# A change to a kernel

A Trainium2 kernel in raw Bass. Each change is traced through the code before it is run; then its result is given, and at the end why.

## The inputs

From the reference program:

~~~python
D_MODEL = 1024
BATCH = 1
SEQ = 1024
DEPTH = 1
CTX_LEN = 256
GRID_W = 64
GLA_HEADS = 4
GLA_DK = 128
GLA_DV = 256
GLA_KW = GLA_HEADS * GLA_DK
GLA_VW = GLA_HEADS * GLA_DV
GATE_RANK = 16
GATE_NORM = 16.0
CHUNK = 64
ROPE_BASE = 10000.0
POOL_WINDOWS = (2, 4, 8, 16)
POOL_GROUPS = 4
POOL_W = D_MODEL
POOL_GW = POOL_W // POOL_GROUPS
EPS = 1e-6
IN_SPLITS = (GLA_KW, GLA_KW, GLA_VW, GLA_VW, GATE_RANK, GATE_RANK, POOL_W, POOL_W, D_MODEL, D_MODEL)
D_IN = 2 * GLA_KW + 2 * GLA_VW + 2 * GATE_RANK + 2 * POOL_W + 2 * D_MODEL
HEAD_DIM = 64
N_HEADS = D_MODEL // HEAD_DIM
N_FOX_HEADS = N_HEADS // 2
N_SB_HEADS = N_HEADS - N_FOX_HEADS
FOX_WIDTH = N_FOX_HEADS * HEAD_DIM
SB_WIDTH = N_SB_HEADS * HEAD_DIM
MIX_WIDTH = FOX_WIDTH + SB_WIDTH
IN_COLS = 3 * FOX_WIDTH + N_FOX_HEADS + 3 * SB_WIDTH
D_FF = ((8 * D_MODEL // 3 + 127) // 128) * 128
CONV_WIDTH = 3
BLOCK_Q = 128
_drawn_inputs = setup_inputs
def setup_inputs(seed=0):
    out = dict(first_inputs(seed))
    for name, value in second_inputs(seed + 1).items():
        if name != "x":
            out[name + "_2"] = value
    return out
def setup_inputs(seed=0):
    import zlib
    import numpy as np
    out = dict(_drawn_inputs(seed))
    spreads = {}
    factors = {'b_mod': 3.776, 'conv_b_2': 5.013}
    for name, (base, spread) in spreads.items():
        noise = np.random.default_rng([zlib.crc32(name.encode()), seed]).standard_normal(out[name].shape)
        drawn = base * np.exp(spread * noise) if base else spread * noise
        out[name] = __import__('jax').numpy.asarray(drawn.astype(out[name].dtype))
    for name, factor in factors.items():
        out[name] = (out[name] * factor).astype(out[name].dtype)
    return out
~~~

## The kernel

This version passes the check below. Parts that the changes do not touch are left out, as marked.

~~~python
import numpy as np
import concourse.bass as bass
from concourse import mybir
F32 = mybir.dt.float32
F32R = mybir.dt.float32r
BF16 = mybir.dt.bfloat16
U8 = mybir.dt.uint8
U16 = mybir.dt.uint16
ALU = mybir.AluOpType
ACT = mybir.ActivationFunctionType
AX = mybir.AxisListType
P = 128
D = 1024
KT = D // P
T = 1024
TT = T // P
TC = 256
NB = 512
EPS = 1e-6
HEADS, DK, DV = 4, 128, 256
RANK = 16
GATE_NORM = 16.0
GRID_W = 64
CH = 128
# ... lines 25 to 33 left out
HD = 64
S_HEADS = 8
# ... lines 36 to 59 left out
GLA_JOBS = 10
# ... lines 61 to 71 left out
        self.known, self.at, self.n, self.loop, self.sems = known, {}, {}, {}, {}
# ... lines 73 to 76 left out
    def mark(self, engine, name, ins, turn=None):
        ins.then_inc(self.sems[engine], 1)
        self.n[engine] += 1
        key = (engine, name) if turn is None else (engine, name, turn)
        assert key not in self.at, key
        self.at[key] = (self.n[engine], self.loop.get(engine))
        return ins
    def value(self, engine, name, turn=None):
# ... lines 85 to 88 left out
        if (engine, name) not in table:
# ... lines 90 to 94 left out
        before, per = self.known.get(loop, (0, 1))
        return before + (n - before) + turn * per
    def wait(self, eng, engine, name, turn=None):
        if type(turn) is int and turn < 0:
            return
        eng.wait_ge(self.sems[engine], self.value(engine, name, turn))
    def wait_last(self, eng, engine, names, turn=None):
        self.wait(eng, engine, max(names, key=lambda name: self.value(engine, name, 0)), turn)
# ... lines 103 to 107 left out
        self.before = self.n[engine]
        self.before_settled = self.n[engine, "settled"]
    def leave(self, engine, turns):
        per = self.n[engine] - self.before
        self.at[self.loop[engine]] = (self.before, per)
# ... lines 113 to 115 left out
def program(nc, a, out, known):
    base = (nc.sbuf_base + 511) // 512 * 512
    KB = 1024
    END = 229344 - base
    def sb(name, off, shape, dt=F32):
        return nc.alloc_sbuf_tensor_at(name, shape, dt, offset=base + off)[tuple(slice(None) for _ in shape)]
# ... lines 122 to 128 left out
    ident = sb("ident", C0 + 1152, [P, P])
    ones = sb("ones", C0 + 1664, [P, P])
# ... lines 131 to 136 left out
    epsc = sb("epsc", C0 + 4128, [P, 1])
# ... lines 138 to 144 left out
    G = [nc.alloc_psum_tensor(f"G{s}", [P, 2 * NB], F32)[:, :] for s in range(2)]
    S2 = nc.alloc_psum_tensor("S2", [P, 2 * NB], F32)[:, :]
    U2 = nc.alloc_psum_tensor("U2", [P, 2 * NB], F32)[:, :]
    U = [U2[:, 0:NB], U2[:, NB:2 * NB]]
    def scratch(name, shape):
        return nc.dram_tensor(name, shape, F32, kind="Internal").ap()
# ... lines 151 to 153 left out
    o_d, x2_d = scratch("o_d", (KT, P, T)), scratch("x2_d", (KT, P, T))
    sem = nc.alloc_semaphore
    w_landed = [sem("w_landed0"), sem("w_landed1")]
    w_hi_made, w_ready, gemm_done = sem("w_hi_made"), sem("w_ready"), sem("gemm_done")
    S = Steps(known)
    S.start(nc, ("pe", "act", "dve", "pool"))
    engines = {"pe": nc.tensor, "act": nc.scalar, "dve": nc.vector, "pool": nc.gpsimd}
    def passes(slot, mov, tiles, dst, n_cols=T, late=None):
        return products((w_hi[:, slot], w_lo[:, slot]), mov, tiles, dst, n_cols, late)
    def products(weights, mov, tiles, dst, n_cols, late=None):
        (whi, wlo), (hi, lo) = weights, mov
# ... lines 165 to 180 left out
    def load_w(j, slot, src, kt=KT, first=False):
# ... lines 182 to 188 left out
        dst, src = w_hi[:, slot, 0:kt, :], w_raw[:, slot, 0:kt, :]
# ... lines 190 to 213 left out
    def take(name, shape, dt=F32, size=None):
        nonlocal o
        n = int(np.prod(shape[1:])) * {F32: 4, F32R: 4, BF16: 2, U8: 1}[dt]
        step = 512 if n >= 4096 else 32
        at = o = (o + step - 1) // step * step
        o = (o + n + 31) // 32 * 32
        assert o <= END, (name, o, END)
        return sb(name, at, shape, dt)
# ... lines 222 to 274 left out
    SLOTS = len(pre_w)
    ALL_PRE = PRE_JOBS + [("lr", 0)]
# ... lines 277 to 284 left out
        at = GLA_JOBS * (n - 1) if n < 5 else GLA_JOBS * ((n - 5) // 2) + 2 + (n - 5) % 2
# ... lines 286 to 289 left out
        src, kt = pre_src(*ALL_PRE[j])
# ... lines 291 to 296 left out
        hi, raw = pre_w[j % SLOTS][0][:, 0:kt, :], pre_raw[j % SLOTS][:, 0:kt, :]
# ... lines 298 to 309 left out
        (hi, lo), raw = (t[:, 0:kt, :] for t in pre_w[j % SLOTS]), pre_raw[j % SLOTS][:, 0:kt, :]
# ... lines 311 to 334 left out
    HALF = KT // 2
    def turned_into(q):
        return U[0] if q == 5 else G[1][:, NB:2 * NB]
    with nc.Block() as block:
# ... lines 339 to 528 left out
            def square(k):
                act.wait_ge(x_landed[k], 16)
                if k in (1, 2):
                    S.wait(act, "dve", "ctx squares added")
                elif k:
                    S.wait(act, "dve", ("squares added", k - 2))
                S.mark("act", ("squares", k), act.activation(sq[:, k % 2, :] if k else acc, xT[:, k, :], ACT.Square))
# ... lines 536 to 662 left out
            def do(name, ins):
                S.mark("dve", name, ins)
                S.wait(v, "dve", name)
# ... lines 666 to 674 left out
            def add_squares(k):
                S.wait(v, "act", ("squares", k))
                if k > 1:
                    S.wait(v, "dve", ("squares added", k - 1))
                S.mark("dve", ("squares added", k), v.tensor_tensor(acc, acc, sq[:, k % 2, :], ALU.add))
# ... lines 680 to 813 left out
        L = [take("sums_f", [P, T + 8]), take("sums_b", [P, T + 8])]
        vT = take("vT", [P, T])
        V = take("V", [P, TT, DV])
        E = [take("exps0", [P, T]), take("exps1", [P, T])]
        X = [take(f"scaled{i}", [P, T]) for i in range(4)]
# ... lines 819 to 826 left out
        PAIRS = len(LEVELS) + 2
# ... lines 828 to 890 left out
        def _(pe):
# ... lines 892 to 1012 left out
            for k in range(KT):
                S.wait(pe, "dve", ("b lo", k))
                for w, mov in ((w_hi, H[0]), (w_hi, H[1]), (w_lo, H[0])):
                    for n in range(2):
                        cols = slice(n * NB, (n + 1) * NB)
# ... lines 1018 to 1022 left out
        def _(act):
# ... lines 1024 to 1034 left out
            def swap():
                for q in range(4):
                    src = q ^ 1
# ... lines 1038 to 1064 left out
            def exps(h, w):
                for e in range(2):
# ... lines 1067 to 1070 left out
                    src = L[0][:, 0:T] if w == PAIRS - 1 and e == 0 else E[e]
# ... lines 1072 to 1084 left out
            def gate(h, i):
                dst = (raw, sw)[i % 2]
# ... lines 1087 to 1166 left out
        def _(v):
            def me(name, h):
                S.wait(v, "dve", name, h)
# ... lines 1170 to 1183 left out
            def sums(h):
# ... lines 1185 to 1206 left out
            def exponents(h, w):
# ... lines 1208 to 1212 left out
                _, kl, kr = block_view(E[0], s)
                _, ql, qr = block_view(E[1], s)
# ... lines 1215 to 1302 left out
        a_landed, x2_stored = sem("a_landed"), sem("x2_stored")
# ... lines 1304 to 1320 left out
        def low_parts(j0, first, pairs, kt=KT):
# ... lines 1322 to 1373 left out
        def _(sp):
# ... lines 1375 to 1383 left out
        def _(g):
# ... lines 1385 to 1388 left out
        def _(pe):
# ... lines 1390 to 1398 left out
        def _(act):
# ... lines 1400 to 1416 left out
            for k in range(KT):
# ... lines 1418 to 1420 left out
                act.dma_start(x2_d[k], X2[:, k, :]).then_inc(x2_stored, 16)
# ... lines 1422 to 1425 left out
        def _(v):
            def do(name, ins):
                S.mark("dve", name, ins)
                return name
            def me(name, turn=None):
                S.wait(v, "dve", name, turn)
            for k in range(KT):
# ... lines 1433 to 1435 left out
                S.wait(v, "act", "a hi", k)
# ... lines 1437 to 1439 left out
            with v.Fori(0, KT // 2) as i:
                for m in range(2):
# ... lines 1442 to 1448 left out
                    S.wait(v, "act", f"mix hi {m}", i)
# ... lines 1450 to 1453 left out
            for k in range(KT):
# ... lines 1455 to 1458 left out
                S.wait(v, "act", "out square", k)
                S.mark("dve", "out sum", v.tensor_tensor(bs[:, 0, :] if end else S2, S2, bs[:, 0, :], ALU.add), k)
                S.wait(v, "act", "out scaled square", k)
                S.mark("dve", "out scaled sum", v.tensor_tensor(bs[:, 1, :] if end else U2, U2, bs[:, 1, :], ALU.add), k)
                S.wait(v, "act", "out hi", k)
                S.wait(v, "dve", "out job", k)
                S.mark("dve", "out lo", v.scalar_tensor_tensor(A[1][:, k, :], X2[:, k, :], gains[:, k:k + 1], A[0][:, k, :].bitcast(F32), ALU.mult, ALU.subtract), k)
        o = 0
        ROUNDS = 2 * HEADS
# ... lines 1468 to 1501 stand in the diff
        E = [G[1], U2]
        X = "sf"
        def tile_of(g):
            return X[g // TILES % 2], g % TILES // TT, g % TT
        def out_row(r):
            return r // 2 + (HEADS if X[r % 2] == "s" else 0)
        GROUP_AT, n_groups = {}, 0
# ... lines 1509 to 1512 left out
        ROUND_GROUPS = n_groups // ROUNDS
        def last_group(g):
            return GROUP_AT[g][-1][0] if g >= 0 else -1
        PIECE_AT = {n: [n] for n in range(6)} | {6: [6, 7]} | {n: [n + 1] for n in range(7, 14)} | {14: [15, 16], 15: [17]}
        EVAC_AT = [{3: 0, 6: 1, 8: 2, 11: 3, at: 4} for at in (14, 13)]
        def stream(s):
            q, n = divmod(s + SHIFT, TILES)
            return q + 1, n
        U_AT, U_FREE = {}, []
        def use_u(key, free):
# ... lines 1523 to 1539 stand in the diff
            for n in range(2):
                mm = nc.tensor.matmul(dst[n], ones, src[:, n * NB:(n + 1) * NB], start=True, stop=True)
# ... lines 1542 to 1544 left out
        def blocks_of(bank, w):
            return bank[:, 0:w * P].rearrange("p (b t) -> p b t", t=P)
        def own_rows(hh):
# ... lines 1548 to 1553 stand in the diff
        def _(sp):
            load_w(J_FL, J_FL % 2, slab(w_in2, 0))
            for j in range(J_ATT, J_OUT2):
                load_w(j, j % 2, slab(w_in2, j - J_ATT + 1))
            load_pair(J_OUT2, a["w_out_2"], 0)
            sp.wait_ge(gemm_done, J_OUT2)
# ... lines 1560 to 1568 stand in the diff
            for j in (J_FL, J_ATT, J_ATT + 1):
                split(j, j % 2, j // 2 + 1)
            for j in range(J_ATT + 2, J_OUT2 + 2):
                S.wait(g, "act", "w high", j)
                g.tensor_tensor(w_lo[:, j % 2], w_raw[:, j % 2], w_hi[:, j % 2].bitcast(F32), ALU.subtract).then_inc(w_ready, 1)
            g.sem_inc(w_hi_made, J_OUT2 - J_ATT)
            for k in EARLY_TILES:
                g.wait_ge(o_landed[k], 16)
                S.mark("pool", "heads hi", g.tensor_tensor(chunks(A[0][:, k, :]), chunks(A[1][:, k, :].bitcast(F32)), ones.unsqueeze(1).to_broadcast([P, TT, P]), ALU.mult), k)
                S.wait(g, "pool", "heads hi", k)
# ... lines 1579 to 1581 left out
        def _(pe):
# ... lines 1583 to 1585 left out
            S.wait(pe, "dve", "out lo", FL_FIRST - 1)
            def forget_logits(tiles):
                for t in tiles:
                    if t == KT - 1:
                        S.wait(pe, "dve", "out lo", KT - 1)
# ... lines 1591 to 1602 left out
            S.wait(pe, "dve", "out lo", KT - 2)
            forget_logits(range(FL_FIRST, KT)).then_inc(gemm_done, 1)
# ... lines 1605 to 1607 left out
            def piece(q, p):
                h, part = divmod(p, 3)
# ... lines 1610 to 1618 left out
                cols = slice(half * NB, half * NB + NB)
                for k in (range(0, 3), range(3, 6), range(6, 8))[part]:
                    for w, m, first, last in ((w_hi, A[0], k == 0, False), (w_hi, A[1], False, False), (w_lo, A[0], False, k == KT - 1)):
                        mm = pe.matmul(bank, w[:, j % 2, k, :], m[:, k, cols], start=first, stop=last)
                if part == 2 and half == 0:
# ... lines 1624 to 1639 stand in the diff
                t = slice(tt * P, (tt + 1) * P)
                for b in range((w + NB - 1) // NB):
                    cols = slice(b * NB, min(w, (b + 1) * NB))
                    pe.matmul(z[:, cols], Qh[hh][:, t], Ks[hh][:, cols], start=True, stop=False)
# ... lines 1644 to 1688 stand in the diff
                    scores(s + 2)
                if q == 0 and n == 0:
                    rstd_spread("rstd12", S2, bs[:, 0, :])
                if q == 0 and n == 3:
# ... lines 1693 to 1710 stand in the diff
                    for t in EARLY_TILES:
                        S.wait(pe, "pool", "heads lo", t)
                    S.wait(pe, "dve", "first", STEPS - 1)
# ... lines 1714 to 1718 left out
            def late(k, tiles, first, last):
                for t in tiles:
                    for w, m in ((w_hi, A[0]), (w_hi, A[1]), (w_lo, A[0])):
                        for n in range(2):
                            mm = pe.matmul(G[0][:, n * NB:(n + 1) * NB], w[:, (J_OUT2 + k) % 2, t, :], m[:, t, n * NB:(n + 1) * NB],
# ... lines 1724 to 1736 stand in the diff
                early(k)
                S.wait(pe, "dve", "out2 late", k - 1)
                late(k, range(HEADS), True, True).then_inc(gemm_done, 1)
        @block.scalar
        def _(act):
            S.wait(act, "pe", "out summed")
            S.mark("act", "root1", act.activation(ss[:, 0, :], G[1][:, 0:TT], ACT.Sqrt, scale=1.0 / D, bias=epsc))
            S.wait(act, "dve", "mean2")
            S.mark("act", "root2", act.activation(ss[:, 1, :], ssp[:, 0, :], ACT.Sqrt, scale=1.0 / D, bias=epsc))
            def rstd_copied(name, dst, bank):
# ... lines 1747 to 1755 stand in the diff
            S.wait(act, "act", "f abs")
# ... lines 1757 to 1763 stand in the diff
                S.mark("act", "w high", act.activation(w_hi[:, j % 2], w_raw[:, j % 2], ACT.Copy), j)
            def q_high(q, hh):
                Qh = SETS[q % 2][0]
                if hh == 0:
                    S.wait(act, "dve", "evac", 6 * q + 1)
                    S.wait(act, "pe", "z", TILES * (q - 1) - 1)
                act.activation(Qh[hh][other_rows(hh), :], qt[own_rows(hh), :], ACT.Copy)
                S.mark("act", f"q high {hh}", act.activation(Qh[hh][own_rows(hh), :], qt[own_rows(hh), :], ACT.Copy), q)
            def k_high(q):
                Ks = SETS[q % 2][2]
                S.wait(act, "dve", "evac", 6 * q + 3)
# ... lines 1775 to 1791 stand in the diff
                S.wait(act, "dve", "first", g - 2)
                S.mark("act", "not", act.activation(nots[g % 2][:, 0:w], Z[g % 2][:, 0:w], ACT.Sigmoid, scale=-1.0), g)
            def taken(g):
                w = (g % TT + 1) * P
                S.wait(act, "pe", "turned", last_group(g - 2))
                S.mark("act", "taken", act.activation(pr[g % 2][:, 0:w], Z[g % 2][:, 0:w], ACT.Sigmoid), g)
            def probs(g):
# ... lines 1799 to 1818 stand in the diff
                q, n = stream(s)
# ... lines 1820 to 1834 stand in the diff
                    if n == 11:
                        k_high(q)
# ... lines 1837 to 1839 left out
                if s == -1:
                    S.wait(act, "dve", "forget sums")
                    act.dma_start(nf_d, fwork[0:S_HEADS, :]).then_inc(nf_stored, 16)
                r, m = divmod(s, TILES)
                if 0 <= s < STEPS:
                    if X[r % 2] == "s" and m == 4:
                        if r == 0:
                            act.wait_ge(nf_stored, 16)
                        S.wait(act, "dve", "first", s - m - TT - 1)
                        act.dma_start(fsum[0], nf_d[r:r + 1, :].to_broadcast([P, T])).then_inc(nf_landed[0], 16)
# ... lines 1850 to 1869 stand in the diff
            S.mark("act", "fox spread", act.activation(gs[:, 0, :], U2, ACT.Copy))
            for k in range(KT):
                S.wait(act, "dve", "out2 job", k)
                S.wait(act, "dve", "out2 sum", k - 1)
# ... lines 1874 to 1876 left out
        def _(v):
            def do(name, ins, turn=None):
                S.mark("dve", name, ins, turn)
                return name
            def me(name, turn=None):
                S.wait(v, "dve", name, turn)
# ... lines 1883 to 1891 left out
            do("rstd12", v.tensor_tensor(ss[:, 1, :], ss[:, 1, :], ss[:, 0, :], ALU.mult))
            me("rstd12")
            def diagonals(name, dst, rstd):
                do(f"{name} diagonals", v.tensor_tensor(dst.rearrange("p (t c) -> p t c", c=P), ident.unsqueeze(1).to_broadcast([P, TT, P]),
                                                        rstd.unsqueeze(2).to_broadcast([P, TT, P]), ALU.mult))
            diagonals("rstd12", bs[:, 0, :], ss[:, 1, :])
# ... lines 1898 to 1904 stand in the diff
            for n in range(2):
                for hh in range(2):
                    other = other_rows(hh)
                    v.tensor_scalar(SETS[n][1][hh][other, :], SC[other, :], 0.0, None, ALU.mult)
            def evac(q, h):
                m, half = divmod(h, 2)
                if m == 0:
                    S.wait(v, "pe", "v turned", 2 * q - 1)
                elif m == 1:
                    S.wait(v, "act", "q high 1", q)
                    me("q low", q)
                else:
                    S.wait(v, "act", "k high", q)
# ... lines 1918 to 1921 left out
                    v.wait_ge(gemm_done, J_ATT + 3 * q + m + 1)
                cols = slice(half * NB, half * NB + NB)
# ... lines 1924 to 1930 stand in the diff
                    own = own_rows(hh)
                    ins = v.tensor_tensor(Ql[hh][own, :], qt[own, :], Qh[hh][own, :].bitcast(F32), ALU.subtract)
                do("q low", ins, q)
            def k_low(q):
                Ks = SETS[q % 2][2]
                S.wait(v, "act", "k high", q)
# ... lines 1937 to 1953 stand in the diff
                    if g % TILES:
# ... lines 1955 to 1977 stand in the diff
            def normed(k):
                do("x2 normed", v.scalar_tensor_tensor(X2[:, k, :], X2[:, k, :], par[:, R0["f1"] + k:R0["f1"] + k + 1], R1, ALU.mult, ALU.mult), k)
            for s in range(-TILES - SHIFT, STEPS + 1):
                q, n = stream(s)
                if n == 0 and 1 <= q <= ROUNDS:
# ... lines 1983 to 1992 stand in the diff
                    if n == 12:
                        k_low(q)
                if s == -TILES:
                    S.wait(v, "act", "f ln")
                    do("forget logs", v.scalar_tensor_tensor(g8, g8, 0.0, l8, ALU.min, ALU.subtract))
                    me("forget logs")
# ... lines 1999 to 2009 stand in the diff
            me("heads rstd")
            for x, name in enumerate(("sb", "fox")):
                diagonals(name, bs[:, x, :], ss[:, x, :])
            S.wait(v, "act", "sb spread")
# ... lines 2014 to 2016 left out
            for k in range(KT):
# ... lines 2018 to 2033 left out
                S.wait(v, "act", "out2 square", k)
                do("out2 sum", v.tensor_tensor(S2, S2, bs[:, 1, :], ALU.add), k)
                me("out2 sum", k)
                S.wait(v, "act", "out2 hi", k)
# ... lines 2038 to 2052 left out
        rows_landed, fin_landed = [sem(f"down_rows_landed{f}") for f in ROWS], sem("final_row_landed")
        PAIRS = [S2, U2, G[1]]
# ... lines 2055 to 2065 left out
        def _(sp):
# ... lines 2067 to 2094 left out
        def _(g_):
# ... lines 2096 to 2112 left out
        def _(pe):
# ... lines 2114 to 2164 left out
            def rows(t, fs, ns=(0, 1)):
# ... lines 2166 to 2172 left out
            def turned(t):
# ... lines 2174 to 2207 left out
        def _(act):
# ... lines 2209 to 2273 left out
        def _(v):
            def do(name, ins):
                S.mark("dve", name, ins)
                return name
# ... lines 2278 to 2350 left out
        def _(act):
# ... lines 2352 to 2354 left out
def slabs(w, cols, r0=0, kt=KT):
    return np.stack([w[r0:r0 + kt * P, c:c + P].reshape(kt, P, P).transpose(1, 0, 2) for c in cols])
def layout(inputs):
    one = {n: np.asarray(v) for n, v in inputs.items()}
    one |= {n: v[0] for n, v in one.items() if n not in ("c_ctx", "final_norm_g", "final_norm_g_2")}
    rows = [one[n].reshape(-1, P) for n in ("c", "c_ctx", "norm_g", "b_mod", "b_gate_f", "b_gate_b", "gla_norm_g", "pool_scale",
# ... lines 2361 to 2392 left out
    half = np.array([1, 2, 4, 8])[:, None]
# ... lines 2394 to 2407 left out
def kernel(**inputs):
# ... lines 2409 to 2416 left out
    _, steps = write_down({})
    nc, _ = write_down(steps)
    return run(nc, [arrays], core_ids=[0]).results[0]["out"]
~~~

## The check

Each version is built for the chip and then run in the instruction-level simulator with its race detector on. The run must end, and the outputs must be finite and agree with the reference within bounds. A version can fail by a data race, a semaphore race, a deadlock, NaN or inf, wrong values, a read of memory that it has not written, or a refusal by the build. The simulator fills memory that was never written with NaN and refuses most reads of bytes that still belong to an earlier tile.

## Change 1, to the kernel above

~~~diff
--- before.py
+++ after.py
@@ -1468,34 +1468,37 @@
         TILES, STEPS, SHIFT = 2 * TT, 2 * TT * 2 * HEADS, 2
         def heads_set(n):
             return [take(f"q_hi{n}{h}", [P, T], F32R) for h in range(2)], [take(f"q_lo{n}{h}", [P, T], F32R) for h in range(2)], \
-                [take(f"k_parts{n}{h}", [P, T], F32R) for h in range(2)], take(f"att_v{n}", [P, TT, P])
+                [take(f"k_parts{n}{h}", [P, T], F32R) for h in range(2)]
         odd = heads_set(1)
-        R1 = take("rstd1", [P, T])
-        ON = take("att_out", [P, TT, P])
+        VP = take("att_v_parts", [P, 2, TT, P], F32R)
         OT = take("att_outT", [P, T])
-        SC = take("rstd12", [P, T])
-        pT = [take(f"probsT{n}", [P, 4, P]) for n in range(2)]
+        SQ = take("head_squares", [P, T])
+        p_at = o
+        pT = [take(f"probsT_{n}", [P, TT, 2 * P], F32R) for n in ("hi", "lo")]
+        R1s, glog, fwork = sb("rstd1", p_at, [P, T]), sb("forget_logits", p_at + 4 * KB, [P, T]), sb("forget_work", p_at + 12 * KB, [P, T])
         fsum = [take(f"forget_sums{n}", [P, T]) for n in range(2)]
-        fwork = take("forget_work", [P, T])
         assert o <= 64 * KB, o
         o = W0 + 64 * KB
+        SC = take("rstd12", [P, T])
+        SETS = [heads_set(0), odd]
         qt = take("projected", [P, T])
-        SETS = [heads_set(0), odd]
         assert o <= W0 + 96 * KB, o
         o = W0 + 96 * KB
         pr = [take("probs0", [P, T]), take("probs1", [P, T])]
         nots = [take("not_taken", [P, T]), fsum[1]]
         left = take("left_over", [P, T + 8])
-        dump = take("squares_made", [P, P])
+        sqt = take("squares_made", [P, NB])
+        R1 = nots[0]
         rs = take("row_sums", [P, TILES])
         mn = take("row_mins", [P, 2, 1])
-        ssp = take("square_sums", [P, ROUNDS, TT])
+        ssp = take("square_sums", [P, 1, TT])
         ss = take("heads_rstd", [P, 2, TT])
         w_in2 = a["w_in_2"]
         o_stored, o_landed = [sem(f"heads_out_stored{k}") for k in range(KT)], [sem(f"heads_out_landed{k}") for k in range(KT)]
         nf_stored, nf_landed, out_stored = sem("forget_sums_stored"), [sem("forget_sums_landed0"), sem("forget_sums_landed1")], [sem("out_stored0"), sem("out_stored1")]
         x2_landed = sem("x2_landed")
-        nf_d = scratch("forget_sums", (S_HEADS, T))
+        nf_d, r1_d = scratch("forget_sums", (S_HEADS, T)), scratch("rstd1_d", (P, T))
+        r1_stored, r1_landed = sem("rstd1_stored"), sem("rstd1_landed")
         Z = [S2, G[1]]
         J, V = G[0][:, 0:NB], G[0][:, NB:2 * NB]
         FIRST_BANKS = [U[0], U[1], J, V, J, V]
@@ -1523,17 +1526,8 @@
             U_AT[key] = len(U_FREE)
             U_FREE.append(free)
         for s in range(-SHIFT, STEPS):
-            q, n = stream(s)
-            if n == 0 and q <= ROUNDS:
-                for half in range(2):
-                    use_u(("v", 2 * (q - 1) + half), ("act", "v copied", 2 * (q - 1) + half))
-            if s > TILES and s % TILES == 2:
-                for half in range(2):
-                    use_u(("o", 2 * (s // TILES - 1) + half), ("act", "outT", 2 * (s // TILES - 1) + half))
             for c, _, _ in GROUP_AT.get(s, ()):
-                use_u(("p", c), ("act", "p copied", c))
-        for half in range(2):
-            use_u(("o", 2 * ROUNDS - 2 + half), ("act", "outT", 2 * ROUNDS - 2 + half))
+                use_u(("p", c), ("dve", "p low", c))
         def bank_of_u(key):
             return U[U_AT[key] % 2]
         def over_features(dst, src):
@@ -1548,6 +1542,13 @@
             return slice(HD * hh, HD * hh + HD)
         def other_rows(hh):
             return own_rows(1 - hh)
+        def out_at(j):
+            x, hh, t0 = tile_of(4 * j)
+            return x, hh, slice(t0 * P, t0 * P + NB)
+        def opens_squares(j):
+            return j // 4 < 2 and out_at(j)[1] == 0
+        def head_values(half):
+            return Z[half][:, NB:T].rearrange("p (k h d) -> p h k d", k=4, h=2)
         LATE = HEADS - 1
         EARLY_TILES = [4, 5, 6, 0, 1, 2, 7]
         @block.sync
@@ -1560,9 +1561,12 @@
             for k in EARLY_TILES:
                 sp.wait_ge(o_stored[k], 16)
                 sp.dma_start(A[1][:, k, :].bitcast(F32), o_d[k]).then_inc(o_landed[k], 16)
-            S.wait(sp, "pe", "values", ROUND_GROUPS * (ROUNDS - 1) - 1)
+            S.wait(sp, "pe", "v turned", 2 * ROUNDS - 1)
             for k in range(KT):
                 sp.dma_start(X2[:, k, :], x2_d[k]).then_inc(x2_landed, 16)
+            sp.wait_ge(r1_stored, 16)
+            S.wait(sp, "dve", "first", TILES * (ROUNDS - 1) - 1)
+            sp.dma_start(R1, r1_d).then_inc(r1_landed, 16)
             loads_of_8(J_OUT2, a["w_out_2"], first=1)
         @block.gpsimd
         def _(g):
@@ -1624,16 +1628,20 @@
                     S.mark("pe", "half", mm, 6 * q + h)
                 elif part == 2:
                     mm.then_inc(gemm_done, 1)
-            def scores(g):
-                x, hh, tt = tile_of(g)
-                r = g // TILES
-                (Qh, Ql, Ks, _), z, w = SETS[r % 2], Z[g % 2], (tt + 1) * P
+            def scored(g):
                 if g < 2:
                     S.wait(pe, "act", ("rstd12 copied", "rstd1 copied")[g], 1)
                 elif tile_of(g - 2)[0] == "f":
                     S.wait(pe, "dve", "first", g - 2)
                 else:
                     S.wait(pe, "act", "taken", g - 2)
+            def scores(g):
+                x, hh, tt = tile_of(g)
+                r = g // TILES
+                (Qh, Ql, Ks), z, w = SETS[r % 2], Z[g % 2], (tt + 1) * P
+                scored(g)
+                if g % TILES in (4, 5):
+                    S.wait(pe, "dve", "v low", 2 * r + g % TILES - 4)
                 if g % TILES == 0:
                     S.wait(pe, "act", "k high", r)
                     S.wait(pe, "dve", "k low", r)
@@ -1644,45 +1652,41 @@
                     pe.matmul(z[:, cols], Ql[hh][:, t], Ks[hh][:, cols], start=False, stop=tt // 4 != b)
                 S.mark("pe", "z", pe.matmul(z[:, tt * P:w], identb, maskb[:, "fs".index(x), :], start=False, stop=True), g)
             def turned(g):
-                S.wait(pe, "act" if tile_of(g)[0] == "f" else "dve", "made", g)
+                S.wait(pe, "dve", "made", g)
                 for c, b0, n in GROUP_AT[g]:
-                    S.wait(pe, *U_FREE[U_AT["p", c] - 2])
+                    if U_AT["p", c] >= 2:
+                        S.wait(pe, *U_FREE[U_AT["p", c] - 2])
                     bank = bank_of_u(("p", c))
                     for b in range(n):
                         mm = pe.transpose(bank[:, b * P:(b + 1) * P], pr[g % 2][:, (b0 + b) * P:(b0 + b + 1) * P], ident)
                     S.mark("pe", "turned", mm, c)
-            def values(g):
+            def values(i):
+                g = 2 * i + 1
                 _, hh, tt = tile_of(g)
-                r, at = g // TILES, g % 4 * HD
-                v = SETS[r % 2][3]
-                if g == 0:
+                r, at = g // TILES, i % 2 * 2 * P
+                if i == 0:
                     S.wait(pe, "dve", "evac", 5)
-                elif g % 4 == 0:
-                    S.wait(pe, "dve", "out", g // 4 - 1)
-                if g % TILES == 0:
-                    S.wait(pe, "act", "v copied", 2 * r + 1)
-                for c, b0, n in GROUP_AT[g]:
-                    S.wait(pe, "act", "p copied", c)
-                    for b in range(n):
-                        mm = pe.matmul(V[:, at:at + HD], pT[c % 2][:, b, :], v[:, b0 + b, own_rows(hh)], start=b0 + b == 0, stop=b0 + b == tt)
-                    S.mark("pe", "values", mm, c)
+                elif i % 2 == 0:
+                    S.wait(pe, "dve", "out", i // 2 - 1)
+                if i % TT == 0:
+                    S.wait(pe, "dve", "v low", 2 * r + 1)
+                order = [(b, n) for b in range(tt) for n in range(2)]
+                order = order[:-1] + [(tt, 0), (tt, 1)] + order[-1:]
+                arrived = -1
+                for b, n in order:
+                    if b // 4 > arrived:
+                        arrived = b // 4
+                        S.wait(pe, "dve", "p low", GROUP_AT[g][arrived][0])
+                    c0 = P if b == tt else 0
+                    mm = pe.matmul(V[:, at + c0:at + 2 * P], VP[:, hh, b, :], pT[n][:, b, c0:2 * P], start=(b, n) == (0, 0), stop=(b, n) == order[-1])
+                S.mark("pe", "values", mm, i)
             def v_turned(r):
                 for half in range(2):
                     S.wait(pe, "dve", "evac", 6 * r + 4 + half)
-                    u = U_AT["v", 2 * r + half]
-                    if u >= 2:
-                        S.wait(pe, *U_FREE[u - 2])
+                    scored(TILES * r + half)
                     for b in range(4):
-                        mm = pe.transpose(U[u % 2][:, b * P:(b + 1) * P], qt[:, (4 * half + b) * P:(4 * half + b + 1) * P], ident)
+                        mm = pe.transpose(Z[half][:, NB + b * P:NB + (b + 1) * P], qt[:, (4 * half + b) * P:(4 * half + b + 1) * P], ident)
                     S.mark("pe", "v turned", mm, 2 * r + half)
-            def out_turned(r):
-                S.wait(pe, "dve", "out", 4 * r + 3)
-                for half in range(2):
-                    u = U_AT["o", 2 * r + half]
-                    S.wait(pe, *U_FREE[u - 2])
-                    for b in range(4):
-                        mm = pe.transpose(U[u % 2][:, b * P:(b + 1) * P], ON[:, 4 * half + b, :], ident)
-                    S.mark("pe", "out turned", mm, 2 * r + half)
             for s in range(-TILES - SHIFT, STEPS):
                 q, n = stream(s)
                 if 0 <= s + 2 < STEPS:
@@ -1693,18 +1697,16 @@
                     rstd_spread("rstd1", G[1], bs[:, 1, :])
                 if q < ROUNDS:
                     piece(q, PIECE_AT[n][0])
-                if s >= 1:
-                    values(s - 1)
-                if n == 0 and 1 <= q <= ROUNDS:
-                    v_turned(q - 1)
-                if s > TILES and s % TILES == 2:
-                    out_turned(s // TILES - 1)
+                if s >= 2 and s % 2 == 0:
+                    values(s // 2 - 1)
+                if 0 <= s < STEPS and s % TILES == 0:
+                    v_turned(s // TILES)
                 if s >= 0:
                     turned(s)
                 if q < ROUNDS:
                     for p in PIECE_AT[n][1:]:
                         piece(q, p)
-            values(STEPS - 1)
+            values(STEPS // 2 - 1)
             def early(k):
                 pe.wait_ge(w_ready, J_OUT2 + k + 1)
                 if k == 0:
@@ -1724,13 +1726,16 @@
                                            start=first and t == 0 and w is w_hi and m is A[0], stop=last and t == LATE and w is w_lo)
                 return mm
             early(0)
-            out_turned(ROUNDS - 1)
+            S.wait(pe, "dve", "squares added", STEPS // 4 - 1)
+            for x in range(2):
+                for t in range(TT):
+                    mm = pe.matmul(S2[:, x * TT + t:x * TT + t + 1], SQ[own_rows(x), t * P:(t + 1) * P], ones[own_rows(x), 0:1], start=True, stop=True)
+            S.mark("pe", "heads summed", mm)
             late(0, range(LATE), True, False)
             S.wait(pe, "dve", "sb diagonals")
             S.mark("pe", "sb spread", over_features(halves_of(S2), bs[:, 0, :]))
             S.wait(pe, "dve", "heads lo", LATE)
             late(0, [LATE], False, True).then_inc(gemm_done, 1)
-            S.wait(pe, "act", "outT", 2 * ROUNDS - 1)
             S.wait(pe, "dve", "fox diagonals")
             S.mark("pe", "fox spread", over_features(U, bs[:, 1, :]))
             for k in range(1, KT):
@@ -1747,9 +1752,10 @@
                 S.wait(act, "pe", f"{name} spread")
                 for n in range(2):
                     S.mark("act", f"{name} copied", act.activation(dst[:, n * NB:(n + 1) * NB], bank[:, n * NB:(n + 1) * NB], ACT.Copy), n)
+            act.wait_ge(x2_stored, 16 * KT)
             rstd_copied("rstd12", SC, S2)
             S.wait(act, "dve", "f projected")
-            g8, l8 = ON.rearrange("p t d -> p (t d)")[0:S_HEADS, :], OT[0:S_HEADS, :]
+            g8, l8 = glog[0:S_HEADS, :], OT[0:S_HEADS, :]
             S.mark("act", "f logit", act.activation(g8, l8, ACT.Identity, bias=fbias[0:S_HEADS, :]))
             S.wait(act, "act", "f logit")
             S.mark("act", "f abs", act.activation(l8, g8, ACT.Abs))
@@ -1757,7 +1763,9 @@
             S.mark("act", "f exp", act.activation(l8, l8, ACT.Exp, scale=-1.0))
             S.wait(act, "act", "f exp")
             S.mark("act", "f ln", act.activation(l8, l8, ACT.Ln, bias=1.0))
-            rstd_copied("rstd1", R1, G[1])
+            rstd_copied("rstd1", R1s, G[1])
+            S.wait(act, "act", "rstd1 copied", 1)
+            act.dma_start(r1_d, R1s).then_inc(r1_stored, 16)
             def w_high(j):
                 act.wait_ge(w_landed[j % 2], 16 * (j // 2 + 1 - J_GLA // 2))
                 act.wait_ge(gemm_done, j - 1)
@@ -1775,17 +1783,19 @@
                 for hh in range(2):
                     ins = act.activation(Ks[hh][own_rows(hh), :], qt[own_rows(hh), :], ACT.Copy)
                 S.mark("act", "k high", ins, q)
-            def v_copied(r):
-                v = SETS[r % 2][3]
-                S.wait(act, "pe", "values", ROUND_GROUPS * (r - 1) - 1)
+            def v_high(r):
+                S.wait(act, "pe", "values", TT * r - 1)
                 for half in range(2):
                     S.wait(act, "pe", "v turned", 2 * r + half)
-                    S.mark("act", "v copied", act.activation(v[:, 4 * half:4 * half + 4, :], blocks_of(bank_of_u(("v", 2 * r + half)), 4), ACT.Copy), 2 * r + half)
-            def probs_copied(g):
-                for c, _, n in GROUP_AT[g]:
+                    S.mark("act", "v high", act.activation(VP[:, :, 4 * half:4 * half + 4, 0:HD], head_values(half), ACT.Copy), 2 * r + half)
+            def p_high(g):
+                cols = slice(g % 2 * P, g % 2 * P + P)
+                S.wait(act, "pe", "values", g // 2 - 1)
+                if g == 0:
+                    act.wait_ge(r1_stored, 16)
+                for c, b0, n in GROUP_AT[g]:
                     S.wait(act, "pe", "turned", c)
-                    S.wait(act, "pe", "values", c - 2)
-                    S.mark("act", "p copied", act.activation(pT[c % 2][:, 0:n, :], blocks_of(bank_of_u(("p", c)), n), ACT.Copy), c)
+                    S.mark("act", "p high", act.activation(pT[0][:, b0:b0 + n, cols], blocks_of(bank_of_u(("p", c)), n), ACT.Copy), c)
             def not_taken(g):
                 w = (g % TT + 1) * P
                 S.wait(act, "pe", "z", g)
@@ -1799,20 +1809,28 @@
                 p = pr[g % 2][:, 0:(g % TT + 1) * P]
                 S.wait(act, "dve", "first", g)
                 n = g % TILES
-                S.mark("act", "made", act.activation(p, p, ACT.Exp, scale=-1.0, bias=mn[:, g % 2, :], accum_out=rs[:, n:n + 1]), g)
-            def squares(r, part):
-                S.wait(act, "dve", "out", 4 * r + 3)
-                for t in range(4 * part, 4 * part + 4):
-                    if (r, t) != (0, 0):
-                        S.wait(act, "act", "square", TT * r + t - 1)
-                    S.mark("act", "square", act.activation(dump, ON[:, t, :], ACT.Square, accum_out=ssp[:, r, t:t + 1]), TT * r + t)
+                S.mark("act", "exp", act.activation(p, p, ACT.Exp, scale=-1.0, bias=mn[:, g % 2, :], accum_out=rs[:, n:n + 1]), g)
+            def out_half(j):
+                _, hh, cols = out_at(j)
+                S.wait(act, "pe", "values", 2 * j + 1)
+                if j % 4 == 0 and j:
+                    act.wait_ge(o_stored[out_row(j // 4 - 1)], 16)
+                S.mark("act", "out half", act.activation(OT[own_rows(hh), cols], V[other_rows(hh), :], ACT.Copy), j)
+            def square(j):
+                x, hh, cols = out_at(j)
+                rows = own_rows("sf".index(x))
+                S.wait(act, "dve", "out", j)
+                if opens_squares(j):
+                    dst = SQ[rows, cols]
+                else:
+                    dst = sqt[rows, :]
+                    S.wait(act, "dve", "squares added", max((i for i in range(j) if not opens_squares(i)), default=-1))
+                S.mark("act", "square", act.activation(dst, OT[own_rows(hh), cols], ACT.Square), j)
             def outT(r):
                 gain = par[:, R0["fg"] + out_row(r):R0["fg"] + out_row(r) + 1] if X[r % 2] == "f" else par[:, R0["sg"] + r // 2:R0["sg"] + r // 2 + 1]
-                if r >= 1:
-                    act.wait_ge(o_stored[out_row(r - 1)], 16)
-                for half in range(2):
-                    S.wait(act, "pe", "out turned", 2 * r + half)
-                    S.mark("act", "outT", act.activation(OT[:, half * NB:(half + 1) * NB], bank_of_u(("o", 2 * r + half)), ACT.Identity, scale=gain), 2 * r + half)
+                S.wait(act, "act", "square", 4 * r + 3)
+                S.mark("act", "outT", act.activation(OT, OT, ACT.Identity, scale=gain), r)
+                S.wait(act, "act", "outT", r)
             def heads_high(k, src):
                 S.mark("act", "heads hi", act.activation(A[0][:, k, :], src, ACT.Copy), k)
             for s in range(-TILES - SHIFT, STEPS + 1):
@@ -1820,15 +1838,19 @@
                 nxt = s + 1
                 if 0 <= nxt < STEPS and tile_of(nxt)[0] == "s":
                     not_taken(nxt)
+                if s >= 5 and s % 4 == 1:
+                    out_half(s // 4 - 1)
                 if s >= 1:
-                    probs_copied(s - 1)
+                    p_high(s - 1)
+                if s >= 1 and s % TILES == 1:
+                    v_high(s // TILES)
+                if s >= 6 and s % 4 == 2:
+                    square(s // 4 - 1)
                 if 0 <= nxt < STEPS:
                     if tile_of(nxt)[0] == "s":
                         taken(nxt)
                     else:
                         probs(nxt)
-                if n == 0 and 1 <= q <= ROUNDS:
-                    v_copied(q - 1)
                 if q < ROUNDS:
                     if n in (6, 7):
                         q_high(q, n - 6)
@@ -1850,20 +1872,15 @@
                     if X[r % 2] == "f" and m == 1:
                         S.wait(act, "dve", "first", s - m - 1)
                         act.dma_start(fsum[1], nf_d[r:r + 1, :].to_broadcast([P, T])).then_inc(nf_landed[1], 16)
-                    if r and m in (2, 3):
-                        if m == 2:
-                            outT(r - 1)
-                            for half in range(2):
-                                S.wait(act, "act", "outT", 2 * r - 2 + half)
-                            act.dma_start(o_d[out_row(r - 1)], OT).then_inc(o_stored[out_row(r - 1)], 16)
-                        squares(r - 1, m - 2)
-            for part in range(2):
-                squares(ROUNDS - 1, part)
+                    if r and m == 2:
+                        outT(r - 1)
+                        act.dma_start(o_d[out_row(r - 1)], OT).then_inc(o_stored[out_row(r - 1)], 16)
+            out_half(STEPS // 4 - 1)
+            square(STEPS // 4 - 1)
             outT(ROUNDS - 1)
-            S.wait(act, "act", "outT", 2 * ROUNDS - 1)
             heads_high(LATE, OT)
-            S.wait(act, "dve", "heads squares")
-            S.mark("act", "heads root", act.activation(ss, ss, ACT.Sqrt, scale=2.0 / D, bias=epsc))
+            S.wait(act, "pe", "heads summed")
+            S.mark("act", "heads root", act.activation(ss, S2[:, 0:2 * TT].rearrange("p (x t) -> p x t", x=2), ACT.Sqrt, scale=2.0 / D, bias=epsc))
             S.wait(act, "pe", "sb spread")
             S.mark("act", "sb spread", act.activation(gs[:, 1, :], S2, ACT.Copy))
             S.wait(act, "pe", "fox spread")
@@ -1898,7 +1915,7 @@
             diagonals("rstd1", bs[:, 1, :], ss[:, 0, :])
             S.wait(v, "act", "rstd12 copied", 1)
             v.wait_ge(gemm_done, J_FL + 1)
-            g8, l8, F8 = ON.rearrange("p t d -> p (t d)")[0:S_HEADS, :], OT[0:S_HEADS, :], fwork[0:S_HEADS, :]
+            g8, l8, F8 = glog[0:S_HEADS, :], OT[0:S_HEADS, :], fwork[0:S_HEADS, :]
             do("f projected", v.tensor_tensor(l8, G[0][0:S_HEADS, :], SC[0:S_HEADS, :], ALU.mult))
             do("left all", v.memset(left[:, T:T + 1], 1.0))
             v.wait_ge(x2_stored, 16 * KT)
@@ -1924,7 +1941,7 @@
                 by = float(HD) ** -0.5 * (-1 if X[q % 2] == "f" else 1) if m == 0 else 1.0
                 do("evac", v.scalar_tensor_tensor(qt[:, cols], FIRST_BANKS[h] if q == 0 else J, by, SC[:, cols], ALU.mult, ALU.mult), 6 * q + h)
             def q_low(q):
-                Qh, Ql = SETS[q % 2][0:2]
+                Qh, Ql, _ = SETS[q % 2]
                 S.wait(v, "pe", "z", TILES * (q - 1) - 1)
                 for hh in range(2):
                     S.wait(v, "act", f"q high {hh}", q)
@@ -1937,17 +1954,16 @@
                 for hh in range(2):
                     ins = v.tensor_tensor(Ks[hh][other_rows(hh), :], qt[own_rows(hh), :], Ks[hh][own_rows(hh), :].bitcast(F32), ALU.subtract)
                 do("k low", ins, q)
-            def chain(g):
+            def first(g):
                 x, hh, tt = tile_of(g)
                 w = (tt + 1) * P
-                p = pr[g % 2][:, 0:w]
                 if x == "f":
                     r = g // TILES
                     if tt == 0:
                         v.wait_ge(nf_landed[hh], 16 * (r // 2 + 1))
                     S.wait(v, "pe", "turned", last_group(g - 2))
                     S.wait(v, "pe", "z", g)
-                    do("first", v.tensor_tensor_reduce(out=p, in0=fsum[hh][:, 0:w], in1=Z[g % 2][:, 0:w], scale=1.0, scalar=1e30,
+                    do("first", v.tensor_tensor_reduce(out=pr[g % 2][:, 0:w], in0=fsum[hh][:, 0:w], in1=Z[g % 2][:, 0:w], scale=1.0, scalar=1e30,
                                                        op0=ALU.add, op1=ALU.min, accum_out=mn[:, g % 2, :]), g)
                 else:
                     S.wait(v, "act", "not", g)
@@ -1955,23 +1971,41 @@
                         me("made", g - 1)
                     n_ = nots[g % 2]
                     do("first", v.tensor_tensor_scan(left[:, T - w:T][:, ::-1], n_[:, 0:w][:, ::-1], n_[:, 0:w], 1.0, ALU.mult, ALU.bypass), g)
+            def made(g):
+                x, _, tt = tile_of(g)
+                w = (tt + 1) * P
+                p, n = pr[g % 2][:, 0:w], g % TILES
+                if x == "f":
+                    S.wait(v, "act", "exp", g)
+                    do("row sum", v.reciprocal(rs[:, n:n + 1], rs[:, n:n + 1]), g)
+                    me("row sum", g)
+                    do("made", v.tensor_scalar(p, p, rs[:, n:n + 1], None, ALU.mult), g)
+                else:
                     S.wait(v, "act", "taken", g)
                     me("first", g)
                     do("made", v.tensor_tensor(p, p, left[:, T - w + 1:T + 1], ALU.mult), g)
-            def out_of(g4):
-                x, hh, t0 = tile_of(4 * g4)
-                r, n0 = 4 * g4 // TILES, 4 * g4 % TILES
-                S.wait(v, "pe", "values", last_group(4 * g4 + 3))
-                if g4 % 4 == 0 and r:
-                    S.wait(v, "pe", "out turned", 2 * r - 1)
-                    S.wait(v, "act", "square", TT * r - 1)
-                dst, src = ON[:, t0:t0 + 4, own_rows(hh)], V[:, 0:4 * HD].rearrange("p (b d) -> p b d", d=HD)
-                if x == "f":
-                    do("row sums", v.reciprocal(rs[:, n0:n0 + 4], rs[:, n0:n0 + 4]), g4)
-                    me("row sums", g4)
-                    do("out", v.tensor_tensor(dst, src, rs[:, n0:n0 + 4].unsqueeze(2).to_broadcast([P, 4, HD]), ALU.mult), g4)
-                else:
-                    do("out", v.tensor_copy(dst, src), g4)
+            def p_low(g):
+                cols = slice(g % 2 * P, g % 2 * P + P)
+                for c, b0, n in GROUP_AT[g]:
+                    S.wait(v, "act", "p high", c)
+                    do("p low", v.tensor_tensor(pT[1][:, b0:b0 + n, cols], blocks_of(bank_of_u(("p", c)), n), pT[0][:, b0:b0 + n, cols].bitcast(F32), ALU.subtract), c)
+            def v_low(r):
+                for half in range(2):
+                    S.wait(v, "act", "v high", 2 * r + half)
+                    ks = slice(4 * half, 4 * half + 4)
+                    do("v low", v.tensor_tensor(VP[:, :, ks, HD:2 * HD], head_values(half), VP[:, :, ks, 0:HD].bitcast(F32), ALU.subtract), 2 * r + half)
+            def out_of(j):
+                _, hh, cols = out_at(j)
+                rows = own_rows(hh)
+                S.wait(v, "act", "out half", j)
+                do("out", v.tensor_tensor(OT[rows, cols], V[rows, :], OT[rows, cols], ALU.add), j)
+            def add_squares(j):
+                if opens_squares(j):
+                    return
+                x, _, cols = out_at(j)
+                rows = own_rows("sf".index(x))
+                S.wait(v, "act", "square", j)
+                do("squares added", v.tensor_tensor(SQ[rows, cols], SQ[rows, cols], sqt[rows, :], ALU.add), j)
             def heads_low(k, src):
                 S.wait(v, "act", "heads hi", k)
                 do("heads lo", v.tensor_tensor(A[1][:, k, :], src, A[0][:, k, :].bitcast(F32), ALU.subtract), k)
@@ -1983,10 +2017,18 @@
                     evac(q - 1, 5)
                 if q < ROUNDS and n in EVAC_AT[q % 2]:
                     evac(q, EVAC_AT[q % 2][n])
+                if 0 <= s + 1 < STEPS:
+                    first(s + 1)
+                if s >= 1:
+                    p_low(s - 1)
+                if s >= 1 and s % TILES == 1:
+                    v_low(s // TILES)
                 if s >= 5 and s % 4 == 1:
-                    out_of((s - 5) // 4)
+                    out_of(s // 4 - 1)
+                if s >= 7 and s % 4 == 3:
+                    add_squares(s // 4 - 1)
                 if 0 <= s + 1 < STEPS:
-                    chain(s + 1)
+                    made(s + 1)
                 if q < ROUNDS:
                     if n == 7:
                         q_low(q)
@@ -1999,11 +2041,11 @@
                     do("forget sums", v.tensor_tensor_scan(F8, g8, g8, 0.0, ALU.add, ALU.bypass))
                 if s == STEPS - 2:
                     v.wait_ge(x2_landed, 16 * KT)
+                    v.wait_ge(r1_landed, 16)
                     normed(0)
                     normed(1)
             out_of(STEPS // 4 - 1)
-            S.wait(v, "act", "square", TT * ROUNDS - 1)
-            do("heads squares", v.tensor_reduce(ss, ssp.rearrange("p (i x) t -> p x t i", x=2), AX.X, ALU.add))
+            add_squares(STEPS // 4 - 1)
             heads_low(LATE, OT)
             S.wait(v, "act", "heads root")
             do("heads rstd", v.reciprocal(ss, ss))
~~~

### Trace

1. Hunks, in order.
- Allocation: the sets lose `att_v`. `VP`, `SQ`, `sqt` and wide `pT` appear. `R1s`, `glog` and `fwork` are laid over `pT`, `SC` moves to W0+64 KB, and `R1` becomes `nots[0]`. `r1_d` and two semaphores are added.
- U banks: `use_u` now lists only probability groups, freed by "p low". New helpers are `out_at`, `opens_squares` and `head_values`.
- SP: new wait before the `X2` loads, and an `R1` load from DRAM.
- PE: `scored`, paired `values(i)`, `v_turned` into bank 1 of `Z`, `out_turned` removed, "heads summed" added.
- ACT: `x2_stored` wait, r1 store, `p_high`, `v_high`, `out_half`, `square`, in-place `outT`.
- DVE: `first`/`made` split, `p_low`, `v_low`, `out_of`, `add_squares`.

2. Does the low region fit? `odd` is 6×4 = 24 KB, `VP` 2·8·128·4 = 8 KB (32), `OT` 36, `SQ` 40 and so p_at = 40 KB. Each `pT` is 8·256·4 = 8 KB (56), and `fsum` 8 KB brings 65536 bytes. The assert is `o <= 64 * KB`: met exactly. At W0+64 KB: `SC` 4 + set 24 + `qt` 4 = 32 KB, again exact. The tail grows by 1536 for `sqt` and shrinks by 224 for `ssp`, +1312 bytes. W0 is left out, so the total against END cannot be formed.

3. Overlays on `pT`. `R1s` covers hi blocks 0–3. `p_high(0)` has `act.wait_ge(r1_stored, 16)`, so the DMA has read it. `glog` covers hi blocks 4–7, first written by `p_high(4)` at ACT s=5. ACT waited for "forget sums" at s=-1. `fwork` at +12 KB is lo blocks 4–7. "p low" of tile 4 waits for "p high" of tile 4, and ACT took `act.wait_ge(nf_stored, 16)` at s=4 before it. All three close.

4. `SC` now lies where `X2` presumably is (the address is left out). ACT has `act.wait_ge(x2_stored, 16 * KT)` before `rstd_copied`, the full 128. On reload SP waits for "v turned" 15, which follows evac 47 (last `SC` read) and the last `qt` read. Set 0's last scores, tile 111, were issued on PE at s=109, before `v_turned(7)` at s=112, and PE matmuls complete in order. k high and k low of round 7 precede evac 46. That closes.

5. `R1 = nots[0]`: the last even stick-breaking tile is 110. SP waits "first" 111, and round 7 is fox and never uses `nots[0]`. `normed` follows `r1_landed`. SP's "first" 111 wait comes after `o_stored[7]` at ACT s=114, so it cannot hang.

6. `v_turned(r)` into `Z[half][:, NB:T]`. The previous users are tiles 16r-2 and 16r-1, which is what `scored(TILES * r + half)` waits for; r=0 takes the "copied" marks. Tiles 16r..16r+3 have w ≤ 512, bank 0 only. Tiles 16r+4 and 16r+5 wait "v low" 2r and 2r+1. Reading bank 1 while PE or DVE uses bank 0 is no collision, as the Trainium skill's PSUM page counts collisions by bank and quadrant.

7. Cycle test at r=1. PE s=16: scores(18), values(7), v_turned(1), turned(16). DVE s=17: evac(2,0) waits "v turned" 3, then first(18) waits the "turned" of tile 16 and z 18, then p_low(16), v_low(1). ACT s=17: out_half(3) waits values 7, then p_high(16), v_high(1). PE s=18: scores(20) waits "v low" 2, whose inputs were all issued. No cycle. At s=g, turned(g) may need "p low" of g-1, DVE s=g, needing p_high(g-1) and turned(g-1): also open.

8. `values(i)`, i=0: tt=1, order (0,0),(1,0),(1,1),(0,1). Start and stop are full 256 columns, and block tt covers only the odd tile. i=63: tt=7, at=256. The second group's start clears bits of a finished group, harmless. Overwriting `pT` columns of tile g waits `values(g // 2 - 1)`. `b // 4` presumes groups of four blocks; `GROUP_AT`'s construction is left out, though a U bank holds four blocks.

9. Arithmetic: `VP[:, hh, b, :]` gives hi values in V rows 0–63 and lo in 64–127, both multiplied by p hi and p lo. hh=0: `out_half` moves V[64:128] to OT[0:64], and `out_of` adds V[0:64]. hh=1 mirrors it. The DVE add has one PSUM input. Fox probabilities are divided by row sums in `made` before turning. Correct. `v_low` has three free dimensions, within the 3-D patterns the skill's scalar-operand page gives tensor_tensor.

10. `OT` reuse: `out_half(4r)` at s=16r+5 waits `o_stored` of round r-1, issued at s=16r+2. `square(4r+3)` precedes the in-place `outT`, so squares are taken before the gain. V reuse: values(2j+2) waits "out" j, which follows "out half" j.

11. `SQ`: j=0,1 open rows 0–63, j=4,5 open rows 64–127, covering every column. square(6) waits "squares added" 3, square(8) waits 7, so `sqt` and the read-back of `SQ` are ordered. j=31 is added after the loop, and PE waits it. The removed `out_turned` wait for the last "out" is covered too, since "squares added" 31 follows "out" 31 on DVE.

12. "heads summed": `SQ[own_rows(x), ...]` for x=0 uses array rows 0–63, for x=1 rows 64–127, both writing one-column results into bank 0 of `S2`. Could these be concurrent row tiles in one bank? The PSUM page says two row tiles may not access a bank together, and that one- or two-column cases give silent errors on silicon. Nothing printed separates t=7 of x=0 from t=0 of x=1. It is one engine's queue, MATMULs start and complete in order, and the addresses are disjoint, so an instruction-level simulator need not see it. It stays a risk. The scale 2/D over 512 features and the `ss` order (sb, fox) match.

13. End of U: "fox spread" waits "fox diagonals", after the last "p low" at DVE s=128. The missing outT wait is thus replaced.

14. Weighing: no certain fault was found. Ranked risks are the row-tile pair in "heads summed" (B), the unseen END total (H) and the unseen group split. The riskiest new access otherwise is the `pT` write over `fwork`, closed by `act.wait_ge(nf_stored, 16)` at s=4. The forecast is that the version will pass.

Verdict before the run: it passes the check (chance of passing: 77 in 100).

### Result

The version failed with a data race.

~~~text
PsumBankConflict: PSUM bank conflict (core 0): PE WRITE(S2) and the earlier PE WRITE(S2) both use PSUM bank 4, partitions 0-31, and nothing orders them: the earlier instruction is PE instruction #8127 and engine PE is only synchronized with PE instructions through #8095. PSUM collision: two Tensor Engine matmuls from different row tiles (stationary operands at SBUF partitions 0 and 64, tiling mode 64x128) write the same PSUM bank quadrant (partitions 0-127 and 0-127) without ordering. The PE array runs different row tiles of one tiling mode concurrently; on trn2 this is NRT error 1004 (PSUM_COLLISION) at 4 or more fp32 columns per matmul and silently wrong sums at 1-2 columns.
Prior Instruction I-12730 :  PE Matmult out=[dt.float32@S2_set+7:[[1024, 128], [1, 1]]] in=[dt.float32@ones_58_set:[[128, 64], [1, 1]], dt.float32@head_squares_8686_set+896:[[1024, 64], [1, 128]]] start_tensor_calc=True stop_tensor_calc=True tile_size=(64, 128) tile_position=(0, 0) 
Current Instruction I-12731 :  PE Matmult out=[dt.float32@S2_set+8:[[1024, 128], [1, 1]]] in=[dt.float32@ones_58_set+8192:[[128, 64], [1, 1]], dt.float32@head_squares_8686_set+65536:[[1024, 64], [1, 128]]] start_tensor_calc=True stop_tensor_calc=True tile_size=(64, 128) tile_position=(64, 0) 
~~~

## Trying a fix

Step 12 of the trace already named this fault. Instruction I-12730 writes column 7 of `S2` from stationary partition 0 and I-12731 writes column 8 from partition 64, both in bank 4. A repair can order them or split the banks; `S2` already owns a second bank.

~~~diff
--- before.py
+++ after.py
@@ -1730,5 +1730,5 @@
             for x in range(2):
                 for t in range(TT):
-                    mm = pe.matmul(S2[:, x * TT + t:x * TT + t + 1], SQ[own_rows(x), t * P:(t + 1) * P], ones[own_rows(x), 0:1], start=True, stop=True)
+                    mm = pe.matmul(S2[:, x * NB + t:x * NB + t + 1], SQ[own_rows(x), t * P:(t + 1) * P], ones[own_rows(x), 0:1], start=True, stop=True)
             S.mark("pe", "heads summed", mm)
             late(0, range(LATE), True, False)
@@ -1881,5 +1881,5 @@
             heads_high(LATE, OT)
             S.wait(act, "pe", "heads summed")
-            S.mark("act", "heads root", act.activation(ss, S2[:, 0:2 * TT].rearrange("p (x t) -> p x t", x=2), ACT.Sqrt, scale=2.0 / D, bias=epsc))
+            S.mark("act", "heads root", act.activation(ss, S2.rearrange("p (x n) -> p x n", x=2)[:, :, 0:TT], ACT.Sqrt, scale=2.0 / D, bias=epsc))
             S.wait(act, "pe", "sb spread")
             S.mark("act", "sb spread", act.activation(gs[:, 1, :], S2, ACT.Copy))
~~~

Row tile 0 now writes only the first bank of `S2` and row tile 64 only the second, so the pair shares no bank. "squares added" 31 follows the last DVE read of `Z[0]`, and "heads root" reads the same sixteen sums through a strided view before "sb spread" overwrites them. No buffer or semaphore count changes. The remaining risk is a later fault in the tail that the stopped run never reached, such as a wrong value; passing is likely. Chance of passing: 84 in 100.

The patched version read memory that it had not written, or went out of bounds.

~~~text
RuntimeError: Attempt to read data for sbuf tensor not_taken_8704 (id: 129) accessed memory that's potentially conflicting with
  - tiles_made_7150 (line 121, 
~~~

### A second try, on top of the first

The bank conflict is gone and a fault it hid now shows. The message, cut after "line 121, ", says a read of `not_taken` met bytes of `tiles_made_7150`. Even stick-breaking tiles read only columns they wrote. The change's `R1 = nots[0]` adds reads: `normed` runs at `STEPS - 2` for tiles 0 and 1, and likely in the left-out out2 loop for the rest. By then the tail has rewritten `bs` and `gs`; one is likely `tiles_made_7150`, over W0+104 KB. Step 5 checked earlier users, not writes in the tail. `R1` needs bytes that last through the tail. Before the change it held 28 to 32 KB, now half 1 of `VP`. Giving head 0 that half frees it after "values" 59; `fsum[0]` would be free too, but at bytes unproven in the tail.

~~~diff
--- before.py
+++ after.py
@@ -1489,5 +1489,5 @@
         left = take("left_over", [P, T + 8])
         sqt = take("squares_made", [P, NB])
-        R1 = nots[0]
+        R1 = VP[:, 1].bitcast(F32).rearrange("p t d -> p (t d)")
         rs = take("row_sums", [P, TILES])
         mn = take("row_mins", [P, 2, 1])
@@ -1566,5 +1566,5 @@
                 sp.dma_start(X2[:, k, :], x2_d[k]).then_inc(x2_landed, 16)
             sp.wait_ge(r1_stored, 16)
-            S.wait(sp, "dve", "first", TILES * (ROUNDS - 1) - 1)
+            S.wait(sp, "pe", "values", TT * ROUNDS - TT // 2 - 1)
             sp.dma_start(R1, r1_d).then_inc(r1_landed, 16)
             loads_of_8(J_OUT2, a["w_out_2"], first=1)
@@ -1679,5 +1679,5 @@
                         S.wait(pe, "dve", "p low", GROUP_AT[g][arrived][0])
                     c0 = P if b == tt else 0
-                    mm = pe.matmul(V[:, at + c0:at + 2 * P], VP[:, hh, b, :], pT[n][:, b, c0:2 * P], start=(b, n) == (0, 0), stop=(b, n) == order[-1])
+                    mm = pe.matmul(V[:, at + c0:at + 2 * P], VP[:, 1 - hh, b, :], pT[n][:, b, c0:2 * P], start=(b, n) == (0, 0), stop=(b, n) == order[-1])
                 S.mark("pe", "values", mm, i)
             def v_turned(r):
@@ -1788,5 +1788,7 @@
                 for half in range(2):
                     S.wait(act, "pe", "v turned", 2 * r + half)
-                    S.mark("act", "v high", act.activation(VP[:, :, 4 * half:4 * half + 4, 0:HD], head_values(half), ACT.Copy), 2 * r + half)
+                    for hh in range(2):
+                        ins = act.activation(VP[:, 1 - hh, 4 * half:4 * half + 4, 0:HD], head_values(half)[:, hh], ACT.Copy)
+                    S.mark("act", "v high", ins, 2 * r + half)
             def p_high(g):
                 cols = slice(g % 2 * P, g % 2 * P + P)
@@ -1994,5 +1996,7 @@
                     S.wait(v, "act", "v high", 2 * r + half)
                     ks = slice(4 * half, 4 * half + 4)
-                    do("v low", v.tensor_tensor(VP[:, :, ks, HD:2 * HD], head_values(half), VP[:, :, ks, 0:HD].bitcast(F32), ALU.subtract), 2 * r + half)
+                    for hh in range(2):
+                        ins = v.tensor_tensor(VP[:, 1 - hh, ks, HD:2 * HD], head_values(half)[:, hh], VP[:, 1 - hh, ks, 0:HD].bitcast(F32), ALU.subtract)
+                    do("v low", ins, 2 * r + half)
             def out_of(j):
                 _, hh, cols = out_at(j)
~~~

In round 7 head 0 is tiles 112 to 119, read by values 56 to 59. SP waits for 59, issued on PE at s = 120, and DVE needs `r1_landed` only at s = 126, so no cycle appears. No space is added. Writers and reader of `VP` swap halves together, and each pair of writes is marked on its second instruction, as "k high" is. The risk is the unseen owner of `tiles_made_7150`, or a later prefetch into the low region; reuse of the old bytes lessens it. Chance of passing: 79 in 100.

The patched version passed the check.

The split banks were run alone first, and that run stopped at a read of `not_taken` with no bank conflict reported. The new place of `R1` was run only on top of them, and no patched version was run on a chip. The patch cures both faults and keeps the change's design; the `R1` load now waits for "values" 59. That `bs` or `gs` owned the bytes stays a guess at left-out lines. "By then the tail has rewritten `bs` and `gs`" is false of `normed(0)` and `normed(1)`: they precede those writes.

## Why change 1 failed

The deciding rule for the first fault is in the Trainium skill's PSUM page: different row tiles may not write one bank and quadrant at the same time. Disjoint columns do not help. Before the change, ACT's `accum_out` and a DVE `tensor_reduce` made these sums, so no half-height matmuls met in a bank.

A chip would be harmed: the page and the first message both report silently wrong sums at 1–2 columns, the width used here.

The second fault has a rule of its own: a tile laid over another needs its bytes free from its load to its last read, not only at the load. Before the change `R1` had a slot of its own in the low region, and `nots[0]` was dead once the last even stick-breaking tile had read it. With `R1 = nots[0]` those bytes had to stay live into the tail. Which tail write took them rests on left-out addresses; a write between the `R1` load and a later `normed` is the likely order.

The trace in hindsight. Step 12 went wrong. It found the exact pair and cited the rule, then kept it only as a risk: "MATMULs start and complete in order, and the addresses are disjoint, so an instruction-level simulator need not see it."

Disjoint addresses are no protection, because the rule goes by bank and quadrant. Queue order is none either: the PSUM page measured this collision between two writes of the same engine from different row tiles. That a simulator with a race detector would miss it was assumed, with nothing printed to support it. The printed lines sufficed for this fault, and step 14 still wrote "no certain fault was found".

Step 5 asked whether the earlier users of `nots[0]` were finished and whether `normed` follows the load. It did not ask what is written over those bytes before the last `normed`. The addresses of `bs` and `gs` are left out, so the second fault could not be proven from the printed lines, but it belonged among the risks of step 14. The patched version passed once `R1` had left `nots[0]`. The recounted byte sums of step 2 hold.

To carry over. When a change adds matmuls with fewer than 128 contraction rows, list each one's start partition and output bank. Matmuls from two row tiles of one tiling mode that write one PSUM bank and quadrant are a fault where only queue order stands between them, even at disjoint columns. When a buffer moves onto another tile's bytes, check every writer of them up to its last read, not only the users before its load.
